# A change to a kernel

A Trainium2 kernel in Tile. Each change is traced through the code before it is run; then its result is given, and at the end why.

## The inputs

From the reference program:

~~~python
D_MODEL = 1024
BATCH = 1
SEQ = 512
DEPTH = 1
N_HEADS = 8
HEAD_DIM = 64
D_ATT = N_HEADS * HEAD_DIM
IDX_HEADS = 8
IDX_DIM = 32
TOPK_MAX = 256
Q_BLOCK = 128
D_RNN = 1024
RNN_BLOCKS = 16
RNN_BW = D_RNN // RNN_BLOCKS
CONV_W = 4
LRU_C = 8.0
D_FF = 2816
EPS = 1e-6
SPLITS = (D_ATT, HEAD_DIM, HEAD_DIM, IDX_HEADS * IDX_DIM, IDX_DIM, IDX_HEADS,
          D_RNN, D_RNN, D_MODEL, D_MODEL)
N_IN = sum(SPLITS)
kernel_name = "hybrid_dsa_rglru_macaron"
_drawn_inputs = setup_inputs
def setup_inputs(seed: int = 0) -> dict:
    key = jax.random.key(seed)
    ks = jax.random.split(key, 24)
    f32 = jnp.float32
    def w(k, shape, fan_in):
        return jax.random.normal(k, shape, f32) * (fan_in ** -0.5)
    def gain(k, shape):
        return 1.0 + 0.01 * jax.random.normal(k, shape, f32)
    u = jax.random.uniform(ks[13], (DEPTH, D_RNN), f32, minval=0.9, maxval=0.999)
    a0 = u ** (1.0 / LRU_C)
    lam = jnp.log(a0) - jnp.log1p(-a0)
    return {
        "x": jax.random.normal(ks[0], (BATCH, SEQ, D_MODEL), f32),
        "ffn1_norm": gain(ks[1], (DEPTH, D_MODEL)),
        "ffn1_wg": w(ks[2], (DEPTH, D_MODEL, D_FF), D_MODEL),
        "ffn1_wu": w(ks[3], (DEPTH, D_MODEL, D_FF), D_MODEL),
        "ffn1_wd": w(ks[4], (DEPTH, D_FF, D_MODEL), D_FF),
        "mix_norm": gain(ks[5], (DEPTH, D_MODEL)),
        "w_in": w(ks[6], (DEPTH, D_MODEL, N_IN), D_MODEL),
        "conv_w": w(ks[7], (DEPTH, CONV_W, D_RNN), CONV_W),
        "conv_b": 0.01 * jax.random.normal(ks[8], (DEPTH, D_RNN), f32),
        "rg_wa": w(ks[9], (DEPTH, RNN_BLOCKS, RNN_BW, RNN_BW), RNN_BW),
        "rg_ba": 0.01 * jax.random.normal(ks[10], (DEPTH, D_RNN), f32),
        "rg_wx": w(ks[11], (DEPTH, RNN_BLOCKS, RNN_BW, RNN_BW), RNN_BW),
        "rg_bx": 0.01 * jax.random.normal(ks[12], (DEPTH, D_RNN), f32),
        "rg_lam": lam,
        "w_att_proj": w(ks[14], (DEPTH, D_ATT, D_MODEL), D_ATT),
        "w_rnn_proj": w(ks[15], (DEPTH, D_RNN, D_MODEL), D_RNN),
        "w_out": w(ks[16], (DEPTH, D_MODEL, D_MODEL), D_MODEL),
        "ffn2_norm": gain(ks[17], (DEPTH, D_MODEL)),
        "ffn2_wg": w(ks[18], (DEPTH, D_MODEL, D_FF), D_MODEL),
        "ffn2_wu": w(ks[19], (DEPTH, D_MODEL, D_FF), D_MODEL),
        "ffn2_wd": w(ks[20], (DEPTH, D_FF, D_MODEL), D_FF),
        "final_norm": gain(ks[21], (D_MODEL,)),
    }
def setup_inputs(seed=0):
    import zlib
    import numpy as np
    out = dict(_drawn_inputs(seed))
    spreads = {}
    factors = {'ffn1_norm': 8.0,
     'mix_norm': 7.183,
     'conv_b': 12.101,
     'rg_ba': 64.0,
     'rg_bx': 64.0,
     'ffn2_norm': 55.463,
     'final_norm': 30.109}
    for name, (base, spread) in spreads.items():
        noise = np.random.default_rng([zlib.crc32(name.encode()), seed]).standard_normal(out[name].shape)
        drawn = base * np.exp(spread * noise) if base else spread * noise
        out[name] = __import__('jax').numpy.asarray(drawn.astype(out[name].dtype))
    for name, factor in factors.items():
        out[name] = (out[name] * factor).astype(out[name].dtype)
    return out
~~~

## The kernel

This version passes the check below. Parts that the changes do not touch are left out, as marked.

~~~python
from contextlib import ExitStack
import numpy as np
import concourse.bass as bass
import concourse.tile as tile
from concourse import mybir
from concourse._compat import with_exitstack
from concourse.masks import make_identity
F32 = mybir.dt.float32
F32R = mybir.dt.float32r
AF = mybir.ActivationFunctionType
ALU = mybir.AluOpType
P = 128
S = 512
D = 1024
KD = D // P
DFF = 2816
KF = DFF // P
NH = 8
HD = 64
TOPK = 128
QB = 128
NQ = S // QB
EPS = 1e-6
NEG = -3.0e38
TAKEN = -3.4e38
SPLIT = -3.2e38
ENGINES = {mybir.EngineType.PE, mybir.EngineType.DVE, mybir.EngineType.Activation, mybir.EngineType.Pool, mybir.EngineType.SP}
EARLY, LATE, SLACK, HEADS = 0.3, 1.0, 1.5, 4
AHEAD, GATELAG = 5, 8.0
SLACKI = 2.5
GROUP = 2
AS = 3
SLOTS = 60
RAWS = 3
QLAG = 10.0
WARM = 8
HS = S // 2
LEAD = 4
PLAIN, PAIRS, TAIL = 6, 8, 3
DIRECT = 4
SUMS_FROM, SUMS_TO, SUMS_LEFT = 8, 60, 8
ORDER = """
i0 i1 k0 v0 e0 e1 q0 q1 x0 x1 x2 x3 g0 a0 x4 g1 g2 q2 q3 g3 r2 r3
x5 a1 x6 r4 g4 x7 a2 g5 g6 r5 r6 g7 a3 a4 a5 r7 a6 a7 R0 R1 R2 R3
R4 R5 R6 A0 A1 A2 A3 A4 A5 R7 A6 A7 O0 O1 O2 O3 O4 O5 O6 O7
"""
V_G1, V_GM, V_G2, V_GF = 0, 8, 16, 24
V_CW, V_CB, V_BA, V_BX, V_LAM = 32, 64, 72, 80, 88
NV = 96
class Plan:
    HOP = {"PE": 0.2, "DVE": 0.12, "ACT": 0.12, "POOL": 0.15, "SP": 0.0, "DMA": 0.0}
    SAME = 0.08
    def __init__(self):
        self.clear()
    def clear(self):
        self.time = dict.fromkeys(("PE", "DVE", "ACT", "POOL", "SP", "DMA"), 0.0)
        self.ready, self.read, self.writer, self.table = {}, {}, {}, None
        self.live = {}
    def seen(self, name, by):
        writer = self.writer.get(name)
        if writer is None:
            return -1.0
        return self.ready[name] + ((0.0 if by == "PE" else self.SAME) if writer == by else self.HOP[writer])
    def engine(self, which, engine):
        return Planned(self, which, engine)
    def add(self, which, cost, outs, ins):
        start = self.time[which]
        for i in ins:
            start = max(start, self.seen(i.name, which))
        for o in outs:
            start = max(start, self.ready.get(o.name, -1.0), self.read.get(o.name, -1.0))
        end = self.time[which] = start + cost
        for i in ins:
            self.read[i.name] = max(end, self.read.get(i.name, 0.0))
        for o in outs:
            self.ready[o.name], self.writer[o.name] = end, which
    def copy(self, out, src, by="SP"):
        size = int(np.prod(out.shape)) * 4
        self.add(by, 0.65, (), (src,))
        if out.shape[0] == P:
            for n in (self.ready, self.read):
                self.time[by] = max(self.time[by], n.get(out.name, 0.0))
        self.time["DMA"] = max(self.time["DMA"], self.time[by]) + size / 3.4e5
        self.writer[out.name] = "DMA"
        self.ready[out.name] = self.read[src.name] = self.time["DMA"] + (3.0 if out.shape[0] == P else QLAG)
    def take(self, tag, tile):
        self.live.setdefault(tag, {})[tile.name] = False
        return tile
    def drop(self, *tiles):
        for held in self.live.values():
            for t in tiles:
                if t.name in held:
                    held[t.name] = True
    def free(self, tag, bufs):
        held, now = self.live.setdefault(tag, {}), self.time["PE"]
        for n in [n for n, dropped in held.items() if dropped and self.read.get(n, 0.0) + 0.2 < now]:
            del held[n]
        return bufs - len(held)
class Planned:
    TABLES = {"Exp": "exp", "Tanh": "exp", "Silu": "silu", "Sqrt": "sqrt", "Sigmoid": "sigmoid"}
    def __init__(self, plan, which, engine):
        self.plan, self.which, self.engine = plan, which, engine
    def cost(self, name, aps, args, summed):
# ... lines 104 to 110 left out
        if self.which == "ACT":
            table = self.TABLES.get(next((a.name for a in args if isinstance(a, AF)), None))
            held = self.plan.table
            same = not table or table == held or (table == "exp" and "Tanh" in str(args) and held in ("sigmoid", "silu"))
            self.plan.table = held if same else table
            load = 0.0 if same else 1.3
# ... lines 117 to 119 left out
        if self.which == "DVE":
            fast = name in ("tensor_scalar", "tensor_copy") and all(bass.MemoryType.PSUM not in str(a.space) for a in aps)
            more = 0.06 * any(a.shape[-1] == 1 for a in aps[1:]) + 0.09 * (aps[0].shape[0] < P)
            if name == "max":
# ... lines 124 to 127 left out
    def dma_start(self, out, src, **kw):
        self.plan.copy(out, src, self.which)
        return self.engine.dma_start(out, src, **kw)
    def __getattr__(self, name):
        call = getattr(self.engine, name)
        def emit(*args, **kw):
            given = list(args) + list(kw.values())
            aps = [a for a in given if hasattr(a, "space")]
            outs = aps[:1] + ([kw["accum_out"]] if "accum_out" in kw else [])
            if name == "tensor_tensor_reduce":
                outs.append(args[-1])
            self.plan.add(self.which, self.cost(name, aps, given, "accum_out" in kw), outs, aps[1:])
            return call(*args, **kw)
        return emit
@with_exitstack
def hybrid_kernel(ctx, tc, xt, vec, w1u, w1d, wm, wki, wrg, watt, wrnn, wout, w2u, w2d, gf, out):
    nc = tc.nc
    plan = Plan()
    V, A = plan.engine("DVE", nc.vector), plan.engine("ACT", nc.scalar)
    G, T = plan.engine("POOL", nc.gpsimd), plan.engine("PE", nc.tensor)
    Q = plan.engine("SP", nc.sync)
    const = ctx.enter_context(tc.tile_pool(name="const", bufs=1))
    resid = ctx.enter_context(tc.tile_pool(name="resid", bufs=1))
    big = ctx.enter_context(tc.tile_pool(name="big", bufs=SLOTS))
    ptp = ctx.enter_context(tc.tile_pool(name="ptp", bufs=1))
    raw = ctx.enter_context(tc.tile_pool(name="raw", bufs=RAWS))
    wsp = ctx.enter_context(tc.tile_pool(name="wsp", bufs=3))
    tmp = ctx.enter_context(tc.tile_pool(name="tmp", bufs=4))
    patt = ctx.enter_context(tc.tile_pool(name="patt", bufs=3))
    small = ctx.enter_context(tc.tile_pool(name="small", bufs=4))
    psp = ctx.enter_context(tc.tile_pool(name="psp", bufs=4, space=bass.MemoryType.PSUM))
    scr = ctx.enter_context(tc.tile_pool(name="scr", bufs=1, space=bass.MemoryType.DRAM))
# ... lines 160 to 162 left out
    def nm(s):
        cnt[0] += 1
        return f"{s}_{cnt[0]}"
    def slot(dt=F32, name="s"):
        return plan.take("slot", big.tile([P, S], dt, tag="slot", name=nm(name)))
    def work(name="t", cols=S):
        return plan.take("tmp", tmp.tile([P, cols], F32, tag="tmp", name=nm(name)))
    def awork(name="a"):
        return patt.tile([P, S], F32, tag="att", name=nm(name))
    def psum(tag="mm"):
        return psp.tile([P, S], F32, tag=tag, name=nm(tag))
    def psaux():
        return psum("aux")
    vt = const.tile([P, NV], F32, name="vt")
    x = [resid.tile([P, S], F32, name=f"x{k}") for k in range(KD)]
    ident = const.tile([P, P], F32, name="ident")
    mean = const.tile([P, P], F32, name="mean")
    epst = const.tile([P, 1], F32, name="epst")
    acc = resid.tile([P, S], F32, name="acc")
    rstd = resid.tile([P, S], F32, name="rstd")
    def col(base, k):
        return vt[:, base + k:base + k + 1]
    WMAX = KD * P
    def wtiles(cols):
        r = raw.tile([P, WMAX], F32, tag="raw", name=nm("wr"))[:, :cols]
        h = wsp.tile([P, WMAX], F32R, tag="wh", name=nm("wh"))[:, :cols]
        l = wsp.tile([P, WMAX], F32R, tag="wl", name=nm("wl"))[:, :cols]
        return r, h, l
    def wsplit(r, h, l):
        A.activation(h, r, AF.Copy)
        V.tensor_sub(l, r, f(h))
    def wload(src, cols):
        r, h, l = wtiles(cols)
        Q.dma_start(r, src)
        wsplit(r, h, l)
        return h, l
    def mm3(ps, w, c, y, start, stop):
        h, l = w
        yh, yl = y
        T.matmul(ps, h[:, c], yh, start=start, stop=False)
        T.matmul(ps, h[:, c], yl, start=False, stop=False)
        T.matmul(ps, l[:, c], yh, start=False, stop=stop)
    def gemm(ps, w, ys, ks, first=True, last=True, m=P, since=0, upto=None):
        n = len(ks)
        for i, k in list(enumerate(ks))[since:upto]:
            mm3(ps, w, slice(i * m, (i + 1) * m), ys[k], first and i == 0, last and i == n - 1)
    def split(src, h, l):
        A.activation(h, src, AF.Copy)
        V.tensor_sub(l, src, f(h))
    def square(k, sq, E):
        if E is A:
            A.activation(sq, x[k], AF.Square)
        else:
            E.tensor_mul(sq, x[k], x[k])
    def norm_sum(k):
        if k == 0:
            square(k, acc, A)
        else:
            sq = work("sq")
            square(k, sq, A)
            V.tensor_add(acc, acc, sq)
            plan.drop(sq)
    def norm_tile(k, g, sums=True):
        if sums:
            norm_sum(k)
        yh, yl = slot(F32R, "yh"), slot(F32R, "yl")
        A.activation(yh, x[k], AF.Copy, scale=col(g, k))
        V.scalar_tensor_tensor(yl, x[k], col(g, k), f(yh), op0=ALU.mult, op1=ALU.subtract)
        return yh, yl
    def waits(which, *tiles, aux=0, att=0, slots=0, key=None, mm=0, tmps=0, late=LATE):
        return which, tiles, aux, att, slots, key, mm, tmps, late
    def norm_steps(*sums, blocks=range(NQ)):
        pc, n = psaux(), len(blocks)
        for i, a in enumerate(sums):
            if i:
                yield waits("PE", a)
            for j, b in enumerate(blocks):
                T.matmul(pc[:, j * QB:(j + 1) * QB], a[:, b * QB:(b + 1) * QB], mean, start=i + j == 0,
                         stop=i == len(sums) - 1 and j == n - 1)
        yield waits("ACT", pc)
        sd = small.tile([P, NQ], F32, tag="st", name=nm("sd"))[:, :n]
        A.activation(sd, pc.rearrange("p (b c) -> p b c", c=QB)[:, :n, 0], AF.Sqrt, bias=epst)
        yield waits("DVE", sd)
        rs = small.tile([P, NQ], F32, tag="m8", name=nm("rs"))[:, :n]
# ... lines 247 to 251 left out
        yield waits("ACT", pb)
        A.activation(rstd[:, blocks[0] * QB:(blocks[-1] + 1) * QB], pb, AF.Copy)
    def norm_rest(steps):
        for _ in steps:
            pass
    lo, hi = slice(0, HS), slice(HS, S)
    class Blocks:
        def __init__(self, a11, a12, a21, a22):
            self.a11, self.a12, self.a21, self.a22 = a11, a12, a21, a22
            self.s1, self.s2, self.s3, self.s4 = (scr.tile([P, S], F32, name=nm("scr")) for _ in range(4))
        def stages(self):
            plain, adds = nc.gpsimd.dma_start, lambda o, i: nc.gpsimd.dma_start(o, i, accum_op=ALU.add)
            return [
                [(nc.sync.dma_start, self.s1, self.a21), (nc.sync.dma_start, self.s3, self.a21)],
                [(adds, self.s1, self.a22), (adds, self.s3, self.a11)],
                [(plain, self.s2, self.s1)],
                [(adds, self.s2, self.a11)],
                [(plain, self.s4, self.s2)],
                [(adds, self.s4, self.a12)],
            ]
    def sums_in_turn(blocks):
        lists, groups = [b.stages() for b in blocks], []
        for n in range(len(lists) + 10):
            groups.append([t for u, l in enumerate(lists) if 0 <= n - u <= 10 and (n - u) % 2 == 0 for t in l[(n - u) // 2]])
        return groups
    def moving_operands(g):
        moving.update((n, []) for n in ("n11", "b21", "t2", "t1", "r", "q", "n22"))
        held = []
        for k in ("pth", "ptl"):
            t = ptp.tile([P, NQ * S], F32R, tag=k, name=nm("cm"))
            held.extend(t[:, i * S:(i + 1) * S] for i in range(NQ))
        def rounded(name, src, sign=1.0):
            o = held.pop(0) if len(held) else slot(F32R, "cm")
            moving[name].append(o)
            A.activation(o[:, lo], src, AF.Copy, scale=sign)
            return o, src
        def moved(name, src, soon=False):
            o, _ = rounded(name, src)
            if soon:
                V.tensor_sub(o[:, hi], src, f(o[:, lo]))
                return
            A.activation(o[:, hi], src, AF.Copy, scale=-1.0)
            G.dma_start(o[:, hi], src, accum_op=ALU.add)
        def negated(o, src):
            V.scalar_tensor_tensor(o[:, hi], src, -1.0, f(o[:, lo]), op0=ALU.mult, op1=ALU.subtract)
        for j in range(KD // 2):
            a, b = slot(F32, "ca"), slot(F32, "cb")
            if j % 2 == 0:
                rs, qs = awork("cr"), slot(F32, "cq")
            r, q = (t[:, (lo, hi)[j % 2]] for t in (rs, qs))
            for o, k in ((a, j), (b, j + KD // 2)):
                V.scalar_tensor_tensor(o, x[k], col(g, k), rstd, op0=ALU.mult, op1=ALU.mult)
            n11 = rounded("n11", a[:, lo], -1.0)
            n22 = rounded("n22", b[:, hi], -1.0)
            V.tensor_sub(r, a[:, hi], b[:, hi])
            V.tensor_sub(a[:, hi], a[:, hi], a[:, lo])
            moved("b21", b[:, lo])
            yield
            negated(*n11)
            V.tensor_sub(a[:, lo], b[:, hi], a[:, hi])
            V.tensor_sub(q, b[:, lo], a[:, lo])
            moved("t1", a[:, hi], j == KD // 2 - 1)
            moved("t2", a[:, lo], j == KD // 2 - 1)
            yield
            negated(*n22)
            moved("r", r)
            moved("q", q)
            yield
    def ffn_act(pg, pu):
        tg, tu = work("tg"), slot(F32, "h")
        V.tensor_mul(tg, pg, rstd)
        A.activation(tg, tg, AF.Silu)
        V.tensor_mul(tu, pu, rstd)
        V.tensor_mul(tu, tu, tg)
        return tu
    def weight_blocks(wu, n0):
        H = KD // 2 * P
        got = []
        for w in range(KF - n0 - DIRECT):
            u, v = (wu[n0 + DIRECT + w // 2 * 2 + i, w % 2] for i in range(2))
            got.append(Blocks(u[:, :H], u[:, H:], v[:, :H], v[:, H:]))
        return got
    class W:
        pass
    def ffn_up(y, wu, n0, hs, g, waiting=(), given=(), ahead=None, blocks=None):
        H = KD // 2 * P
        f0 = n0 + DIRECT
        count = KF - f0
        ws = [W() for _ in range(count)] if blocks else []
        for w, o in enumerate(ws):
            o.j = w % 2
        direct = [(n, j) for n in range(n0, f0) for j in range(2)]
        raws, split_, sums, gates = list(given), [], [], []
        def source(i):
            p, w = stream[i]
            b = blocks[w]
            return {1: b.a11, 2: b.a12, 3: b.s4, 4: b.a22, 5: b.s1, 6: b.s2, 7: b.s3}[p]
        def fetch():
            n = len(raws)
            if n < len(direct):
                r = raw.tile([P, WMAX], F32, tag="raw", name=nm("wr"))
                Q.dma_start(r, wu[direct[n]])
                raws.append(r)
            elif blocks and 2 * (n - len(direct)) < len(stream):
                r = raw.tile([P, WMAX], F32, tag="raw", name=nm("wr"))
                for i in range(2):
                    Q.dma_start(r[:, i * H:(i + 1) * H], source(2 * (n - len(direct)) + i))
                raws.append(r)
        def prepare_direct():
            r = raws[len(split_)]
            h, l = (wsp.tile([P, WMAX], F32R, tag=t, name=nm(t)) for t in ("wh", "wl"))
            split_.append((h, l))
            A.activation(h, r, AF.Copy)
            yield
            V.tensor_sub(l, r, f(h))
# ... lines 367 to 379 left out
        def together(*steps):
            steps = list(steps)
            while steps:
                for i in list(steps):
                    try:
                        next(i)
                    except StopIteration:
                        steps.remove(i)
        def load(w):
            o = W()
            n, o.j = f0 + w // 2 * 2, w % 2
            o.first = n
            o.x = raw.tile([P, WMAX], F32, tag="raw", name=nm("wr"))
            o.s1, o.s3, o.a22 = (slot(F32, t) for t in ("s1", "s3", "a22"))
            u, v = wu[n, o.j], wu[n + 1, o.j]
            Q.dma_start(o.x, u)
            Q.dma_start(o.s1, v[:, :H])
            Q.dma_start(o.s3, v[:, :H])
            Q.dma_start(o.a22, v[:, H:])
            ws.append(o)
            yield
            G.dma_start(o.s1, v[:, H:], accum_op=ALU.add)
            G.dma_start(o.s3, u[:, :H], accum_op=ALU.add)
        stream = []
# ... lines 404 to 409 left out
        def add_weights(i):
            p, w = stream[i] if i < len(stream) else (0, 0)
            o = ws[w]
            if p == 6:
                o.s2 = slot(F32, "s2")
                V.tensor_add(o.s2, o.s1, o.x[:, :H])
            if p == 3:
                o.s4 = slot(F32, "s4")
                V.tensor_add(o.s4, o.s2, o.x[:, H:])
        def prepare(i):
            if blocks:
                if i % 2 == 0:
                    units.append([wsp.tile([P, WMAX], F32R, tag=t, name=nm(t)) for t in ("wh", "wl")])
# ... lines 423 to 431 left out
            if i % 2 == 0:
                units.append([wsp.tile([P, WMAX], F32R, tag=t, name=nm(t)) for t in ("wh", "wl")])
# ... lines 434 to 458 left out
        def joined(o, t):
            V.tensor_add(o, t[:, lo], t[:, hi])
# ... lines 461 to 501 left out
        def wide_step(i):
# ... lines 503 to 505 left out
            if done:
                p, o, first = done[0], ws[done[1]], ws[done[1] - 1]
                copies(p, o)
                if p in (2, 3):
                    reads(p, o, first)
            if i + LEAD < len(stream):
                prepare(i + LEAD)
            if done and p not in (2, 3):
                reads(p, o, first)
            for t in ready:
                A.activation(t, t, AF.Silu)
        def results(i):
            p, w = stream[i]
            o = ws[w]
            if p == 1:
# ... lines 521 to 547 left out
        with tc.manual_schedule(engines=ENGINES):
# ... lines 549 to 551 left out
            operands, norm = moving_operands(g), norm_steps(acc)
            for d, (n, j) in enumerate(direct):
                sums.append(psum(("aux", "mm")[n % 2]))
                if d == 1:
                    norm_rest(norm)
                    hs.extend(ffn_act(*p) for p in waiting)
                gemm(sums[d], split_[d], y, range(KD), last=False, upto=KD // 2)
                steps = [results_direct(d - 1)] if d else []
                if d + 2 < len(direct):
# ... lines 561 to 566 left out
                if d == 0:
                    for _ in range(3):
                        next(norm)
                if blocks:
                    pass
                elif d in (4, 6):
                    load_ = load(len(ws))
                if d >= 4 and not blocks:
                    next(load_, None)
                if d > 1:
                    next(operands, None)
                gemm(sums[d], split_[d], y, range(KD), first=False, since=KD // 2)
                if d > 1:
                    next(operands, None)
            for _ in operands:
                pass
            for i in range(len(stream)):
                products(i)
                if not i:
                    together(results_direct(len(direct) - 1))
                if blocks:
                    wide_step(i)
                elif i:
                    results(i - 1)
                if i + LEAD < len(stream):
                    if not blocks:
                        prepare(i + LEAD)
                elif not ahead or i + LEAD - len(stream) < PLAIN - f0:
                    halve(hs, f0 + i + LEAD - len(stream))
                if ahead:
                    ahead(i - len(stream))
                if i % 14 == 12 and i // 14 < f0:
                    halve(hs, i // 14)
                if blocks:
                    if i % 14 == 3:
                        next_sums()
                    continue
                if i % 7 == 1 and len(ws) < count:
                    load_ = load(len(ws))
                next(load_, None)
            if blocks:
                wide_step(len(stream))
            else:
                results(len(stream) - 1)
    def halve(hs, n):
        if type(hs[n]) is not tuple:
            hh, hl = slot(F32R, "hh"), slot(F32R, "hl")
            split(hs[n], hh, hl)
            hs[n] = hh, hl
    class Down:
        pass
    def down_blocks(wd):
        part = lambda b, j: wd[b * (PAIRS // 2) + j // 2][:, j % 2 * S:(j % 2 + 1) * S]
        return [Blocks(*(part(b, j) for b in range(4))) for j in range(PAIRS)]
    def block_down(hs, wd, sums, blocks=None):
        d = Down()
# ... lines 623 to 626 left out
        steps += [(7, j) for j in range(PAIRS)] + [("D", 1, k) for k in (4, 5)] + [(4, j) for j in range(PAIRS)]
        index = {s: i for i, s in enumerate(steps)}
        tasks = {}
        def task(i, *fs):
            tasks.setdefault(i, []).extend(fs)
        def block(b, j):
            i, half = b * (PAIRS // 2) + j // 2, j % 2 * S
            return wd[i][:, half:half + S]
        units, turned, ra, raws, s3, ones = {}, {}, {}, {}, {}, {}
        def source(i):
            if steps[i][0] == "D":
                _, h, k = steps[i]
                return wd[2 * PAIRS + h * (PLAIN // 2) + k // 2][:, k % 2 * S:(k % 2 + 1) * S]
            p, j = steps[i]
            b = blocks[j]
            return {1: b.a11, 2: b.a12, 3: b.s4, 4: b.a22, 5: b.s1, 6: b.s2, 7: b.s3}[p]
        def load_pair(i):
            raws[i] = raw.tile([P, WMAX], F32, tag="raw", name=nm("wr"))
            for n in range(2):
                Q.dma_start(raws[i][:, n * S:(n + 1) * S], source(i + n))
        def split_pair(i):
            units[i // 2] = [wsp.tile([P, WMAX], F32R, tag=t, name=nm(t)) for t in ("wh", "wl")]
            wsplit(raws.pop(i), *units[i // 2])
        def fetch(key, i):
            def load():
                raws[key] = raw.tile([P, WMAX], F32, tag="raw", name=nm("wr"))
                Q.dma_start(raws[key], wd[i])
            return load
        def unit(i, src):
            def split_():
                if i % 2 == 0:
                    units[i // 2] = [wsp.tile([P, WMAX], F32R, tag=t, name=nm(t)) for t in ("wh", "wl")]
                wsplit(src(), *(t[:, i % 2 * S:(i % 2 + 1) * S] for t in units[i // 2]))
            return split_
        a = lambda j: hs[PLAIN + 2 * j]
        b = lambda j: hs[PLAIN + 2 * j + 1]
        def differences(j):
            def subs():
                if j % 2 == 0:
                    ra[j // 2] = slot(F32, "cr")
                V.tensor_sub(ra[j // 2][:, (lo, hi)[j % 2]], a(j)[:, hi], b(j)[:, hi])
                V.tensor_sub(a(j)[:, hi], a(j)[:, hi], a(j)[:, lo])
            return subs
        SRC = {1: lambda j: a(j)[:, lo], 5: lambda j: a(j)[:, hi], 6: lambda j: a(j)[:, lo], 3: lambda j: b(j)[:, hi],
               7: lambda j: ra[j // 2][:, (lo, hi)[j % 2]], 4: lambda j: a(j)[:, lo], 2: lambda j: b(j)[:, lo]}
        def operand(p, j, soon):
            def make():
                o, src = slot(F32R, "cm"), SRC[p](j)
                turned[p, j] = o
                sign = -1.0 if p in (1, 3) else 1.0
                A.activation(o[:, lo], src, AF.Copy, scale=sign)
                if sign < 0:
                    V.scalar_tensor_tensor(o[:, hi], src, -1.0, f(o[:, lo]), op0=ALU.mult, op1=ALU.subtract)
                elif soon:
                    V.tensor_sub(o[:, hi], src, f(o[:, lo]))
                else:
                    A.activation(o[:, hi], src, AF.Copy, scale=-1.0)
                    G.dma_start(o[:, hi], src, accum_op=ALU.add)
            return make
        def moved_operand(i, p, j):
            if p == 1:
                task(j, differences(j))
            before = {1: 6, 6: 6, 7: i - j - 1, 4: i - index[3, j]}.get(p, 5)
            if p == 6:
                task(i - before - 1, lambda j=j: V.tensor_sub(a(j)[:, lo], b(j)[:, hi], a(j)[:, hi]))
            if p == 4:
                task(i - before - 1, lambda j=j: V.tensor_sub(a(j)[:, lo], b(j)[:, lo], a(j)[:, lo]))
            task(i - before, operand(p, j, p != 4))
        used = []
        assert len(steps) % 2 == 0
        for i, st in enumerate(steps):
# ... lines 698 to 718 left out
            elif p == 7:
                src = lambda j=j: s3[j]
            else:
                src = lambda j=j: sums[j]
            if p == 5:
                def base(j=j):
                    Q.dma_start(sums[j], block(2, j))
                def add(j=j):
                    G.dma_start(sums[j], block(3, j), accum_op=ALU.add)
                task(3 * j // 2 + 2, base)
                task(3 * j // 2 + 4, add)
            if p == 7:
                def base(j=j):
                    s3[j] = slot(F32, "s3")
                    Q.dma_start(s3[j], block(2, j))
                def add(j=j):
                    G.dma_start(s3[j], block(0, j), accum_op=ALU.add)
                task(i - 27, base)
                task(i - 25, add)
            if p == 6:
                def one(j=j):
                    ones[j] = work("a1")
                    Q.dma_start(ones[j], block(0, j))
                def second(j=j):
                    V.tensor_add(sums[j], sums[j], ones[j])
# ... lines 744 to 746 left out
                def fourth(j=j):
                    G.dma_start(sums[j], block(1, j), accum_op=ALU.add)
# ... lines 749 to 751 left out
        used.sort()
        for n, (first, last, key, i) in enumerate(used):
            at = first - 5
            if n >= RAWS:
# ... lines 756 to 758 left out
        def tasks_at(i):
            for t in tasks.pop(i, ()):
                t()
        d.steps, d.index, d.tasks, d.tasks_at, d.units, d.turned = steps, index, tasks, tasks_at, units, turned
        return d
    ADDS = {1: [(0, 0, -1)], 5: [(1, 1, 1)], 6: [(1, 0, -1)], 3: [(1, 0, -1)], 7: [(1, 1, 1)], 2: [(0, 0, 1)], 4: [(0, 1, 1)]}
    CHAIN = {6: 1, 7: 1, 4: 1, 3: 5}
# ... lines 766 to 771 left out
    WS = [wtiles(KD * P) for _ in range(3)]
    WP = [psum() for _ in range(3)]
# ... lines 774 to 776 left out
    CH = 2
    for k in range(KD):
        if k:
            Q.dma_start(x[k], xt[k])
        if k % CH == 0:
            c = slice(k * P, (k + CH) * P)
            for i in range(3):
                (nc.scalar if i and not k else Q).dma_start(WS[i][0][:, c], wsrc[i][:, c])
    warm = small.tile([P, 1], F32, tag="st", name="warm")
    A.activation(warm, epst, AF.Silu)
    AH = [ptp.tile([P, NQ * S], F32, tag=k, name=nm("ahead")) for k in ("pth", "ptl")]
    AH = [t[:, i * WMAX:(i + 1) * WMAX] for t in AH for i in range(2)]
    for r, src in zip(AH, (w1u[1, 1], w1u[2, 0], w1u[2, 1], w1u[3, 0])):
        Q.dma_start(r, src)
    def given(r):
        h, l = (wsp.tile([P, WMAX], F32R, tag=t, name=nm(t)) for t in ("wh", "wl"))
        wsplit(r, h, l)
        return h, l
    y = []
    for k in range(KD):
        y.append(norm_tile(k, V_G1, False))
        if k % CH == 0:
            c = slice(k * P, (k + CH) * P)
            for r, h, l in WS:
                wsplit(r[:, c], h[:, c], l[:, c])
        for i in range(3):
            mm3(WP[i], WS[i][1:], slice(k * P, (k + 1) * P), y[k], k == 0, k == KD - 1)
    pu, w = psum(), given(AH[0])
    for k in range(KD):
        norm_sum(k)
    gemm(pu, w, y, range(KD))
    hs = []
    sums = []
    d1 = block_down(hs, w1d, sums)
    ffn_up(y, w1u, 2, hs, V_G1, ((WP[0], WP[1]), (WP[2], pu)), AH[1:], d1.tasks_at)
    BLOCKS2U = weight_blocks(w2u, 0)
    BLOCKS2D = down_blocks(w2d)
    sum_groups, sums_done = sums_in_turn(BLOCKS2U + BLOCKS2D), [0]
    def next_sums():
        if sums_done[0] < len(sum_groups):
            for move, o, s_ in sum_groups[sums_done[0]]:
                move(o, s_)
            sums_done[0] += 1
    cc = const.tile([P, 8], F32, name="cc")
    hb = vt[:, V_BX:V_BX + 8]
    def decay():
        zt = slot(F32, "zt")
        z, e, s_, s2 = (zt[:, 8 * i:8 * i + 8] for i in range(4))
        lam = vt[:, V_LAM:V_LAM + 8]
        A.activation(z, lam, AF.Abs)
        A.activation(e, z, AF.Exp, scale=-1.0)
        yield
        V.tensor_scalar(z, e, 2.0, None, op0=ALU.add)
        V.reciprocal(z, z)
        V.tensor_mul(s_, e, z)
        V.tensor_mul(s2, s_, s_)
        V.memset(cc, 1.0 / 17)
        for d in (15, 13, 11, 9, 7, 5, 3, 1):
# ... lines 835 to 837 left out
        yield
        V.tensor_mul(cc, cc, s_)
        V.tensor_scalar(z, lam, -1.0, 0.0, op0=ALU.mult, op1=ALU.max)
        V.scalar_tensor_tensor(cc, cc, 2.0, z, op0=ALU.mult, op1=ALU.add)
# ... lines 842 to 849 left out
    def columns(job):
        return 4 if job[0] == "A" else KD, 40 if job[0] == "k" else P
    def mixer_fetch():
        if len(mixer_raws) < len(jobs):
            job = jobs[len(mixer_raws)]
            n, m = columns(job)
            r = raw.tile([P, WMAX], F32, tag="raw", name=nm("wr"))
            Q.dma_start(r[:, :n * m], kinds[job[0]](int(job[1:])))
            mixer_raws.append(r)
    def mixer_begin():
        if len(mixer_begun) < len(jobs):
            n, m = columns(jobs[len(mixer_begun)])
            r = mixer_raws[len(mixer_begun)]
            h, l = (wsp.tile([P, WMAX], F32R, tag=t, name=nm(t)) for t in ("wh", "wl"))
            if m == P:
                A.activation(h[:, :n * P], r[:, :n * P], AF.Copy)
            else:
                v = lambda t, w: t[:, :n * w].rearrange("p (k c) -> p k c", c=w)
                rv, hv = v(r, m), v(h, P)
                A.activation(hv[:, :, 0:m], rv, AF.Copy)
                A.activation(hv[:, :, m:64], rv[:, :, 0:64 - m], AF.Copy)
            mixer_begun.append((r, h, l))
    def mixer_prepare():
        if len(mixer_ws) < len(mixer_begun):
            n, m = columns(jobs[len(mixer_ws)])
            r, h, l = mixer_begun[len(mixer_ws)]
            if m == P:
                V.tensor_sub(l[:, :n * P], r[:, :n * P], f(h[:, :n * P]))
            else:
                v = lambda t, w: t[:, :n * w].rearrange("p (k c) -> p k c", c=w)
                rv, hv = v(r, m), v(h, P)
                V.tensor_sub(hv[:, :, 64:64 + m], rv, f(hv[:, :, 0:m]))
            mixer_ws.append((h, l))
    y, banks1 = [], {}
    steps, index, last = d1.steps, d1.index, len(d1.steps) - TAIL
    def chain1(p, m):
        key = CHAIN.get(p, p), m // 2
        if key not in banks1:
            banks1[key] = psum("aux" if p == 2 else "mm")
        return banks1[key][:, (lo, hi)[m % 2]]
    def products1(i, ms=range(KD // 2)):
        h, l = (t[:, i % 2 * S:(i % 2 + 1) * S] for t in d1.units[i // 2])
        if steps[i][0] == "D":
            _, half, k = steps[i]
            hh, hl = hs[k]
            for m in ms:
                if k == 0:
                    banks1["D", half, m] = psum("aux")
                c, o = slice(m * P, (m + 1) * P), banks1["D", half, m]
                T.matmul(o, h[:, c], hh, start=k == 0, stop=False)
                T.matmul(o, h[:, c], hl, start=False, stop=False)
# ... lines 901 to 904 left out
        for m in ms:
            starts = p in (1, 2, 5) and j == 0 and m % 2 == 0
            o, c, opens = chain1(p, m), slice(m * P, (m + 1) * P), dict(skip_group_check=True)
            T.matmul(o, h[:, c], t[:, lo], start=starts, stop=False, **opens)
            T.matmul(o, h[:, c], t[:, hi], start=False, stop=False, **opens)
            T.matmul(o, l[:, c], t[:, lo], start=False, stop=j == PAIRS - 1, **opens)
    def result1(p, m, s_, half, sign):
        r = x[half * KD // 2 + m][:, (lo, hi)[s_]]
        V.scalar_tensor_tensor(r, chain1(p, m), 0.5 * sign, r, op0=ALU.mult, op1=ALU.add)
    def results1(i):
        st = steps[i]
        if st[0] == "D":
            if st[2] == PLAIN - 1:
                for m in range(KD // 2):
                    r = x[st[1] * KD // 2 + m]
                    V.scalar_tensor_tensor(r, banks1["D", st[1], m], 0.5, r, op0=ALU.mult, op1=ALU.add)
        elif st[1] == PAIRS - 1:
            for a in ADDS[st[0]]:
                for m in range(KD // 2):
                    result1(st[0], m, *a)
    def norm_round(k, c):
        if c == hi:
            y.append((slot(F32R, "yh"), slot(F32R, "yl")))
        sq = work("sq")
        A.activation(sq[:, c], x[k][:, c], AF.Square)
        A.activation(y[k][0][:, c], x[k][:, c], AF.Copy, scale=col(V_GM, k))
        yield
        V.scalar_tensor_tensor(y[k][1][:, c], x[k][:, c], col(V_GM, k), f(y[k][0][:, c]), op0=ALU.mult, op1=ALU.subtract)
        V.tensor_add(acc[:, c], acc[:, c], sq[:, c])
# ... lines 934 to 945 left out
    with tc.manual_schedule(engines=ENGINES):
# ... lines 947 to 949 left out
        for i in range(last):
            if i == 0:
                for k in ("pth", "ptl"):
                    t = ptp.tile([P, NQ * S], F32, tag=k, name=nm("sm"))
# ... lines 954 to 990 left out
    plan.live = {}
# ... lines 992 to 995 left out
    def aux():
        return plan.take("aux", psaux())
    def main():
        return plan.take("mm", psum())
    def att(name):
        return plan.take("att", awork(name))
# ... lines 1002 to 1004 left out
        which, tiles, na, nt, ns, key, nm, nw, late = item[0]
# ... lines 1006 to 1017 left out
    def advance(items, item):
        try:
            item[0] = next(item[1])
            return True
        except StopIteration:
            items.remove(item)
            return False
# ... lines 1025 to 1077 left out
    def top_keys():
        for _ in range(1, NQ):
# ... lines 1080 to 1084 left out
            for r in range(TOPK // 8):
                m8 = small.tile([P, 8], F32, tag="m8", name=nm("m8"))
# ... lines 1087 to 1092 left out
    def head(qb, half, j, out, before):
# ... lines 1094 to 1098 left out
        KH, KL = KV
# ... lines 1100 to 1106 left out
        st = small.tile([P, 4], F32, tag="st", name=nm("st"))
# ... lines 1108 to 1128 left out
        if not out:
            out["n"] = 0
            for k in ("pth", "ptl"):
                out[k] = ptp.tile([P, NQ * S], F32R, tag=k, name=nm(k)).rearrange("p (b c) -> p b c", c=S)
        pth, ptl = out["pth"], out["ptl"]
        c = slice(j * QB, (j + 1) * QB)
        p3 = pt[:, :nk].rearrange("p (b c) -> p b c", c=QB)
        A.activation(pth[:, :qb + 1, c], p3, AF.Copy)
# ... lines 1137 to 1144 left out
        for b in range(qb + 1):
            T.matmul(po, vvv[:, b, :], pth[:, b, :], start=b == 0, stop=False)
            T.matmul(po, vvv[:, b, :], ptl[:, b, :], start=False, stop=b == qb)
        if qb == NQ - 1 and half:
            plan.drop(VV[0])
        yield waits("ACT", po, att=1)
# ... lines 1151 to 1162 left out
    def tick():
        for item in list(follow):
            while due(item) and advance(follow, item):
                pass
        moved = True
        while moved:
            moved = False
            heads = sum(i[2] for i in active)
            if todo and ready >= {"QS", "index"} and todo[0][0] in AM and heads < HEADS:
                qb, half, j = todo.pop(0)
                n = qb * 2 + half - 1
# ... lines 1174 to 1178 left out
    def idle():
        plan.time["PE"] += 3 * S / 2.4e3
        idles.append(1)
        assert len(idles) < 500, [(i[0], i[1]) for i in follow + active]
        tick()
    idles = []
    lasts, starts_ = {}, {}
    def run_jobs():
# ... lines 1187 to 1189 left out
        for i, job in enumerate(jobs):
            ys, then = uses[job[0]](int(job[1:]))
            n, m = columns(job)
            follow.extend([None, start()] for start in starts_.get(i, ()))
            while plan.free("mm", 4) < 1:
                idle()
            ps = main()
            for k in range(n):
                if m == P:
                    mm3(ps, ws[i], slice(k * P, (k + 1) * P), ys[k], k == 0, k == n - 1)
                else:
                    if k:
                        T.matmul(ps[:m, :], ws[i][0][:, k * P:k * P + m], ys[k][1], start=False, stop=False)
                    T.matmul(ps[:64 + m, :], ws[i][0][:, k * P:k * P + 64 + m], ys[k][0], start=k == 0, stop=k == n - 1)
                    if not k:
                        T.matmul(ps[:m, :], ws[i][0][:, k * P:k * P + m], ys[k][1], start=False, stop=False)
                if k == 1:
                    mixer_begin()
                if k == 2:
                    n_sums = (len(sum_groups) - SUMS_LEFT) * (i - SUMS_FROM) // (SUMS_TO - SUMS_FROM)
                    while sums_done[0] < min(n_sums, len(sum_groups) - SUMS_LEFT):
                        next_sums()
                if k == 3:
                    mixer_prepare()
                    mixer_fetch()
                if k == n - 1:
                    ws[i] = None
                    for pair in lasts.get(i, ()):
                        plan.drop(*pair)
                    follow.append([waits("DVE", ps), then(ps)])
                tick()
        while follow:
            idle()
    wi = const.tile([P, NQ * 8], F32, name="wi")
    KI = slot(F32R, "KI")
    QI = []
    for k in ("pth", "ptl"):
        q = ptp.tile([P, NQ * S], F32R, tag=k, name=nm("QI"))
        QI.extend(q[:, j * S:(j + 1) * S] for j in range(4))
    KV, VV, QS = [], [], []
    gates, ATT, rnn, hrec, RN, SGR, SGA, M, MS, y2 = [], [], [], [], [], [], [], [], [], []
    YN = []
# ... lines 1232 to 1250 left out
    def index_query(t):
        def then(ps):
# ... lines 1253 to 1262 left out
            for j in range(4):
                q = QI[4 * t + j]
                for g, src in enumerate((qh, ql, qh, ql)):
                    yield waits("PE", src)
                    Q.dma_start(f(q[32 * g:32 * g + 32, :]), f(src[32 * j:32 * j + 32, :]))
# ... lines 1268 to 1286 left out
    def key_value(ps):
# ... lines 1288 to 1292 left out
        KH, KL = slot(F32R, "KH"), slot(F32R, "KL")
# ... lines 1294 to 1296 left out
        for b in range(NQ):
            T.transpose(pv[:, b * 64:(b + 1) * 64], kv[64:128, b * QB:(b + 1) * QB], ident[64:128, 64:128])
        for o in (slice(0, 64), slice(64, 128)):
            A.activation(KH[o, :], kv[0:64, :], AF.Copy)
        yield waits("ACT", pv)
# ... lines 1302 to 1390 left out
    GK, GC = (2 / np.pi) ** 0.5, 0.044715
# ... lines 1392 to 1423 left out
        def then(ps):
            yield waits("DVE" if early else "ACT", ps, slots=1, **({"key": "norm"} if early else {}))
            sg = slot(F32, "sg")
            SG.append(sg)
            if early:
                V.tensor_mul(sg, ps, rstd)
                yield waits("ACT", sg)
                A.activation(sg, sg, AF.Tanh, scale=0.5)
            else:
                A.activation(sg, ps, AF.Tanh, scale=0.5)
            plan.drop(ps)
        return then
    def merge_rnn(ps):
        m = SGR.pop(0)
        yield waits("DVE", m)
        V.scalar_tensor_tensor(m, m, 1.0, ps, op0=ALU.add, op1=ALU.mult)
        plan.drop(ps)
        M.append(m)
        if len(M) == KD:
            for r in RN:
                plan.drop(*r)
# ... lines 1445 to 1459 left out
    def output(t):
        def then(ps):
            V.scalar_tensor_tensor(x[t], ps, 0.5, x[t], op0=ALU.mult, op1=ALU.add)
            plan.drop(ps)
            yield waits("ACT", x[t], slots=2, tmps=1)
            y2.append(norm_tile(t, V_G2))
        return then
    class Late:
        def __init__(self, got):
            self.got = got
        def __getitem__(self, k):
            while len(self.got()) <= k:
                idle()
            return self.got()[k]
    AT = []
    def split_attention():
        while active or todo:
            yield waits("SP")
        for at in ATT:
            yield waits("ACT", at, slots=2)
            h, l = slot(F32R, "ath"), slot(F32R, "atl")
            A.activation(h, at, AF.Copy)
            yield waits("DVE", h)
            V.tensor_sub(l, at, f(h))
            plan.drop(at)
            AT.append((h, l))
# ... lines 1486 to 1507 left out
    with tc.manual_schedule(engines=ENGINES):
# ... lines 1509 to 1513 left out
    def turn(k):
        if k == 0:
            for t in ("pth", "ptl"):
                xr.append(ptp.tile([P, NQ * S], F32, tag=t, name=nm("xr")).rearrange("p (m c) -> p m c", m=2))
        ps = psum("mm")
        for m in range(NQ):
            T.transpose(ps[:, m * QB:(m + 1) * QB], x[k][:, m * QB:(m + 1) * QB], ident)
        for h in range(2):
            A.activation(xr[h][:, :, k * P:(k + 1) * P], ps[:, h * HS:(h + 1) * HS].rearrange("p (m c) -> p m c", m=2), AF.Copy)
    banks = {}
    def chain(p, m):
        key = CHAIN.get(p, p), m
        if key not in banks:
            banks[key] = psum("aux" if p == 2 else "mm")
        return banks[key]
# ... lines 1529 to 1549 left out
    def rows(m, half):
        return xr[m // 2][:, m % 2, half * S:(half + 1) * S]
# ... lines 1552 to 1566 left out
    def gains():
        for half in range(2):
            gb.append(slot(F32, "gb"))
            Q.dma_start(gb[-1], gf[half * S:(half + 1) * S].partition_broadcast(P))
    st_ = lambda name, tag: small.tile([P, 4], F32, tag=tag, name=nm(name))
    def squares(m, half, ss, E=A):
        sq, r = work("sq"), rows(m, half)
        if E is A:
            A.activation(sq, r, AF.Square, accum_out=ss)
        else:
            V.tensor_tensor_reduce(sq, r, r, 1.0, 0.0, ALU.mult, ALU.add, ss)
    norms = {}
    def norm_first(m, half):
        ss = norms[m] = st_("ss", "st")
        squares(m, half, ss[:, 0:1])
        V.tensor_scalar(ss[:, 1:2], ss[:, 0:1], 1.0 / D, EPS, op0=ALU.mult, op1=ALU.add)
    def norm_second(m, half):
        squares(m, half, norms[m][:, 2:3])
        norm_root(m)
    def norm_root(m):
        ss = norms[m]
        A.activation(ss[:, 3:4], ss[:, 2:3], AF.Sqrt, scale=1.0 / D, bias=ss[:, 1:2])
        rs = norms[m] = st_("rs", "m8")
        V.reciprocal(rs[:, 0:1], ss[:, 3:4])
    def weighted(m):
        r = rows(m, 0)
        V.tensor_mul(r, r, gb[0])
    def scaled(m, E=Q):
        rs, o = norms[m][:, 0:1], [slot(F32, "o") for _ in range(2)]
        A.activation(o[0], rows(m, 0), AF.Copy, scale=rs)
        E.dma_start(out[m * QB:(m + 1) * QB, :S], o[0])
        V.scalar_tensor_tensor(o[1], rows(m, 1), rs, gb[1], op0=ALU.mult, op1=ALU.mult)
        Q.dma_start(out[m * QB:(m + 1) * QB, S:], o[1])
# ... lines 1600 to 1611 left out
    with tc.manual_schedule(engines=ENGINES):
# ... lines 1613 to 1639 left out
def _tiles(w, kt, m=P):
    k, n = w.shape
    return w.reshape(kt, P, n // m, m).transpose(2, 1, 0, 3).reshape(n // m, P, kt * m)
def _cols(v):
    return v.reshape(-1, KD, P).transpose(2, 0, 1).reshape(P, -1)
def _layout(i):
    def blocks(d):
        t = d[0].reshape(KF, P, 2, S)
        pairs = t[PLAIN:].reshape(PAIRS // 2, 2, 2, P, 2, S).transpose(4, 2, 0, 3, 1, 5).reshape(2 * PAIRS, P, 2 * S)
        plain = t[:PLAIN].reshape(PLAIN // 2, 2, P, 2, S).transpose(3, 0, 2, 1, 4).reshape(PLAIN, P, 2 * S)
        return np.concatenate([pairs, plain])
# ... lines 1651 to 1675 left out
def kernel(**inputs):
    import concourse.bacc as bacc
    from concourse.bass_utils import run_bass_kernel_spmd as run
    arrays = {k: np.ascontiguousarray(v) for k, v in _layout({k: np.asarray(v) for k, v in inputs.items()}).items()}
    nc = bacc.Bacc("TRN2", target_bir_lowering=False, num_devices=1)
    args = [nc.dram_tensor(k, v.shape, mybir.dt.from_np(v.dtype), kind="ExternalInput").ap() for k, v in arrays.items()]
    args.append(nc.dram_tensor("out", (S, D), F32, kind="ExternalOutput").ap())
    with tile.TileContext(nc) as tc:
        hybrid_kernel(tc, *args)
    r = run(nc, [arrays], core_ids=[0])
    return r.results[0]["out"][None]
~~~

## The check

Each version is built for the chip and then run in the instruction-level simulator with its race detector on. The run must end, and the outputs must be finite and agree with the reference within bounds. A version can fail by a data race, a semaphore race, a deadlock, NaN or inf, wrong values, a read of memory that it has not written, or a refusal by the build. The simulator fills memory that was never written with NaN and refuses most reads of bytes that still belong to an earlier tile. Tile gives a tile its slot at its first write; tiles of one tag take their slots in the order in which the code first writes them, while other ready work may be reordered; a deadlock over slots is found when the kernel is built.

## Change 1, to the kernel above

~~~diff
--- before.py
+++ after.py
@@ -26,7 +26,7 @@
 SPLIT = -3.2e38
 ENGINES = {mybir.EngineType.PE, mybir.EngineType.DVE, mybir.EngineType.Activation, mybir.EngineType.Pool, mybir.EngineType.SP}
 EARLY, LATE, SLACK, HEADS = 0.3, 1.0, 1.5, 4
-AHEAD, GATELAG = 5, 8.0
+AHEAD, GATELAG = 8, 12.0
 SLACKI = 2.5
 GROUP = 2
 AS = 3
@@ -38,11 +38,11 @@
 LEAD = 4
 PLAIN, PAIRS, TAIL = 6, 8, 3
 DIRECT = 4
-SUMS_FROM, SUMS_TO, SUMS_LEFT = 8, 60, 8
+SUMS_FROM, SUMS_TO, SUMS_PART = 7, 60, 0.78
 ORDER = """
 i0 i1 k0 v0 e0 e1 q0 q1 x0 x1 x2 x3 g0 a0 x4 g1 g2 q2 q3 g3 r2 r3
 x5 a1 x6 r4 g4 x7 a2 g5 g6 r5 r6 g7 a3 a4 a5 r7 a6 a7 R0 R1 R2 R3
-R4 R5 R6 A0 A1 A2 A3 A4 A5 R7 A6 A7 O0 O1 O2 O3 O4 O5 O6 O7
+R4 R5 R6 R7 A0 A1 A2 A3 A4 A5 A6 A7 O0 O1 O2 O3 O4 O5 O6 O7
 """
 V_G1, V_GM, V_G2, V_GF = 0, 8, 16, 24
 V_CW, V_CB, V_BA, V_BX, V_LAM = 32, 64, 72, 80, 88
@@ -262,7 +262,7 @@
         def stages(self):
             plain, adds = nc.gpsimd.dma_start, lambda o, i: nc.gpsimd.dma_start(o, i, accum_op=ALU.add)
             return [
-                [(nc.sync.dma_start, self.s1, self.a21), (nc.sync.dma_start, self.s3, self.a21)],
+                [(plain, self.s1, self.a21), (plain, self.s3, self.a21)],
                 [(adds, self.s1, self.a22), (adds, self.s3, self.a11)],
                 [(plain, self.s2, self.s1)],
                 [(adds, self.s2, self.a11)],
@@ -270,10 +270,9 @@
                 [(adds, self.s4, self.a12)],
             ]
     def sums_in_turn(blocks):
-        lists, groups = [b.stages() for b in blocks], []
-        for n in range(len(lists) + 10):
-            groups.append([t for u, l in enumerate(lists) if 0 <= n - u <= 10 and (n - u) % 2 == 0 for t in l[(n - u) // 2]])
-        return groups
+        lists = [b.stages() for b in blocks]
+        return [t for n in range(len(lists) + 10) for u, l in enumerate(lists)
+                if 0 <= n - u <= 10 and (n - u) % 2 == 0 for t in l[(n - u) // 2]]
     def moving_operands(g):
         moving.update((n, []) for n in ("n11", "b21", "t2", "t1", "r", "q", "n22"))
         held = []
@@ -598,8 +597,7 @@
                 if i % 14 == 12 and i // 14 < f0:
                     halve(hs, i // 14)
                 if blocks:
-                    if i % 14 == 3:
-                        next_sums()
+                    sums_until(SUMS_PART + (1 - SUMS_PART) * min(1.0, i / (0.9 * len(stream))))
                     continue
                 if i % 7 == 1 and len(ws) < count:
                     load_ = load(len(ws))
@@ -793,29 +791,37 @@
         wsplit(r, h, l)
         return h, l
     y = []
-    for k in range(KD):
-        y.append(norm_tile(k, V_G1, False))
-        if k % CH == 0:
-            c = slice(k * P, (k + CH) * P)
-            for r, h, l in WS:
-                wsplit(r[:, c], h[:, c], l[:, c])
+    pu = psum()
+    with tc.manual_schedule(engines=ENGINES):
+        for k in range(KD):
+            y.append(norm_tile(k, V_G1, False))
+            if k % CH == 0:
+                c = slice(k * P, (k + CH) * P)
+                for r, h, l in WS:
+                    wsplit(r[:, c], h[:, c], l[:, c])
+            for i in range(3 if k < KD - CH else 0):
+                mm3(WP[i], WS[i][1:], slice(k * P, (k + 1) * P), y[k], k == 0, False)
+            if k >= KD // 2:
+                norm_sum(k - KD // 2)
         for i in range(3):
-            mm3(WP[i], WS[i][1:], slice(k * P, (k + 1) * P), y[k], k == 0, k == KD - 1)
-    pu, w = psum(), given(AH[0])
-    for k in range(KD):
-        norm_sum(k)
-    gemm(pu, w, y, range(KD))
+            for k in range(KD - CH, KD):
+                mm3(WP[i], WS[i][1:], slice(k * P, (k + 1) * P), y[k], False, k == KD - 1)
+            if not i:
+                w = given(AH[0])
+        for k in range(KD // 2, KD):
+            norm_sum(k)
+        gemm(pu, w, y, range(KD))
     hs = []
     sums = []
     d1 = block_down(hs, w1d, sums)
     ffn_up(y, w1u, 2, hs, V_G1, ((WP[0], WP[1]), (WP[2], pu)), AH[1:], d1.tasks_at)
     BLOCKS2U = weight_blocks(w2u, 0)
     BLOCKS2D = down_blocks(w2d)
-    sum_groups, sums_done = sums_in_turn(BLOCKS2U + BLOCKS2D), [0]
-    def next_sums():
-        if sums_done[0] < len(sum_groups):
-            for move, o, s_ in sum_groups[sums_done[0]]:
-                move(o, s_)
+    sum_moves, sums_done = sums_in_turn(BLOCKS2U + BLOCKS2D), [0]
+    def sums_until(part):
+        while sums_done[0] < part * len(sum_moves):
+            move, o, s_ = sum_moves[sums_done[0]]
+            move(o, s_)
             sums_done[0] += 1
     cc = const.tile([P, 8], F32, name="cc")
     hb = vt[:, V_BX:V_BX + 8]
@@ -1205,10 +1211,9 @@
                         T.matmul(ps[:m, :], ws[i][0][:, k * P:k * P + m], ys[k][1], start=False, stop=False)
                 if k == 1:
                     mixer_begin()
-                if k == 2:
-                    n_sums = (len(sum_groups) - SUMS_LEFT) * (i - SUMS_FROM) // (SUMS_TO - SUMS_FROM)
-                    while sums_done[0] < min(n_sums, len(sum_groups) - SUMS_LEFT):
-                        next_sums()
+                step = (i + k / n - SUMS_FROM) / (SUMS_TO - SUMS_FROM)
+                if k % 2:
+                    sums_until(SUMS_PART * min(step, 1.0))
                 if k == 3:
                     mixer_prepare()
                     mixer_fetch()
~~~

### Trace

1. The hunks in order:
   - `AHEAD, GATELAG` go from 5, 8.0 to 8, 12.0.
   - `SUMS_LEFT` becomes `SUMS_PART = 0.78`, and `SUMS_FROM` becomes 7.
   - In `ORDER`, `R7` moves before `A0`.
   - The first stage of `Blocks.stages` moves from the SP queue to the Pool queue (DRAM tiles s1, s3).
   - `sums_in_turn` returns a flat list of moves instead of groups.
   - `ffn_up` with blocks calls `sums_until` at every i.
   - The opening FFN part goes under `manual_schedule`, with k = 6, 7 taken last and `norm_sum` moved (WP banks, `pu`, acc, tags wh, wl, tmp, slot).
   - `run_jobs` calls `sums_until` at odd k.

2. Opening part, PSUM. `WP` holds three "mm" tiles and `pu = psum()` is the fourth of bufs=4, as before. For k = 0..5, each WP[i] gets `mm3(..., k == 0, False)`. The tail then gives k = 6 with start False, and k = 7 with stop True. Each bank sees k = 0..7 once, with one start and one stop. The groups lie in different banks, so the Trainium skill's warning about two open groups sharing a zero region is not met. `gemm(pu, ...)` keeps its own start and stop.

3. Does every PE read have its operand written earlier in engine order? Columns k, k+1 are split at even k (0, 2, 4, 6) into `WS[i][1:]`. Matmuls for k = 5 use the split made at k = 4, and the tail uses the split made at k = 6. `y[k]` is appended before its use. The order of the writes closes this.

4. Can the fixed order deadlock over wh/wl (bufs=3)? WS takes three. `given(AH[0])` comes after the tail of i = 0, so the fourth wh needs WS[0]'s h, whose last reader is the k = 7 matmul just emitted. PE reaches that matmul without waiting for `given`. ACT waits for it there, while PE goes on to WP[1] and WP[2], whose operands ACT wrote earlier. DVE's subtract follows ACT. There is no cycle.

5. Next, acc and tmp. At k = 4 `norm_sum(0)` writes acc through `square(k, acc, A)`. k = 5, 6, 7 add tiles 1..3, and the last loop adds 4..7. All eight squares enter once, before `norm_steps(acc)` in `ffn_up`. Each `sq` is written by ACT and read by DVE in the same order, so the four tmp buffers turn over. y takes 16 of 60 slots. DMA loads of x, WS and AH are issued before the block.

6. Names. `sums_until` is defined after the first `ffn_up` call. That call passes no `blocks`, so the branch is not entered. The later call runs after the definition. Printed uses of `next_sums`, `sum_groups` and `SUMS_LEFT` are all replaced.

7. Count the moves. There are 18 up blocks (22 - 4) and 8 down blocks, 26 in all, each with 2+2+1+1+1+1 = 8 moves: 208. Turns n = 0..9 hold 2,2,4,4,5,5,6,6,7,7 = 48. Turns 10..25 hold 8 each, reaching 176. The rest hold 6,6,4,4,3,3,2,2,1,1 = 32. The total agrees.

8. Is a sum read before it is written? Old code: 28 turns by the end of the mixer, so block 17 (turn 27) was complete. New code: there are 64 jobs. Step is negative up to the early part of job 7, which issues nothing, and reaches 1 at job 60. Moves issued are then the first integer not below 162.24, which is 163. That is turns 0..23 (160) plus three of turn 24. Turn 24 begins with u = 14, its last stage. So blocks 0..14 are complete, and 15, 16, 17 are not. The question is real.

9. Block 15 ends at move 169, block 16 at 177, block 17 at 183. In `ffn_up`, `sums_until` gives 208·(0.78 + 0.22·i/113.4) = 162.24 + 0.4035·i. Those moves are issued by about i = 17, 36 and 51. The stream has 126 entries; its construction is left out, but `if i % 7 == 1 and len(ws) < count: load_ = load(len(ws))` in the other mode shows seven entries per block in block order. Block 15 is then used near i = 98 or later, 16 and 17 near 112 or later. Three raw buffers of two entries and LEAD = 4 cannot prefetch fifty entries. The margin holds.

10. Down blocks u = 18..25: s1 and s3 end at turn u+2, at most 27, so by move 182 (i ≈ 49). s2 ends at turn 31, move 202, i ≈ 99. s4 of the last ends at move 208. At i = 113 the target is 207.84, so move 208 is issued there. `ahead(i - len(stream))` then stands at -13, while the first loads are at -9. Nothing is read unwritten on the printed lines.

11. Order between moves. Stage 0 is now a Pool plain copy and stage 1 an accumulating add onto the same DRAM tile. The Trainium skill says DMAs through one engine are not ordered, and an accumulate beside another access loses writes, so a completion wait is required. These are tiles from `scr`, whose dependencies Tile tracks; `[(plain, self.s2, self.s1)]` followed by an add to s2 was already such a Pool pair. HWDGE fetches wait likewise. A DRAM-to-DRAM plain copy without cast is legal from Pool.

12. Can the Pool queue deadlock? For its data, a sum move waits only on earlier sum moves. Pool's `accum_op` moves for operands behind them are delayed, not trapped. The skill's 65,535-per-engine limit concerns SP and ACT queues; these moves are [128, 512], and the same shape already ran from Pool.

13. `R7` before `A0`. `merge_rnn` pops SGR in order and works in place on that tile. At the eighth M it drops RN, which lowers slot use. R0 already needs all of RN. `merge_att` is partly left out; having all M ready before A0 only adds readiness.

14. `AHEAD` and `GATELAG`. Their uses fall in left-out lines. Emission is gated by `plan.free` counts for printed tags, and `idle` asserts fewer than 500 idles. Greater lookahead could press on slots; no printed line shows a failure.

15. Weighing: no fault follows from the printed lines. The riskiest new access is the late fetch of blocks 15..17, which are unfinished when the second FFN begins; it is closed by `sums_until(SUMS_PART + (1 - SUMS_PART) * min(1.0, i / (0.9 * len(stream))))`, which issues them dozens of steps ahead. What doubt is left lies in the unseen use of `AHEAD`, where a slot deadlock would be the likeliest fault. The forecast is a pass.

Verdict before the run: it passes the check (chance of passing: 79 in 100).

### Result

The version passed the check. It also gave the right result on a Trainium2 chip.

## Why change 1 passed

A near version deadlocked:

~~~text
DeadlockException: Deadlock detected!
Tile wh_33_282 (needed by I-284, InstActivation from kernel.py::140) is waiting for a slot of tag 'wh' of pool 'wsp' (bufs=3); all of that tag's slots are held by wh_3_117, wh_6_120, wh_9_123.
Tile wr_52_372 (needed by I-373, InstDMACopy from kernel.py::130) is waiting for a slot of tag 'raw' of pool 'raw' (bufs=3); all of that tag's slots are held by wr_42_341, wr_43_343, wr_44_345.
If the tiles on a line above must be live at the same time, raise bufs= for their tag or give some of them another tag.
  line 1685, in kernel: with tile.TileContext(nc) as tc:
~~~

From that version to this one:

~~~diff
--- before.py
+++ after.py
@@ -800,9 +800,12 @@
                 for r, h, l in WS:
                     wsplit(r[:, c], h[:, c], l[:, c])
-            for i in range(3):
-                mm3(WP[i], WS[i][1:], slice(k * P, (k + 1) * P), y[k], k == 0, k == KD - 1)
+            for i in range(3 if k < KD - CH else 0):
+                mm3(WP[i], WS[i][1:], slice(k * P, (k + 1) * P), y[k], k == 0, False)
             if k >= KD // 2:
                 norm_sum(k - KD // 2)
-            if k == KD - 2:
+        for i in range(3):
+            for k in range(KD - CH, KD):
+                mm3(WP[i], WS[i][1:], slice(k * P, (k + 1) * P), y[k], False, k == KD - 1)
+            if not i:
                 w = given(AH[0])
         for k in range(KD // 2, KD):
~~~

The easiest place to break is the fixed engine order in the opening block. `wh` has three slots, held by the three `WS` tiles until PE's k = 7 matmuls have read them. `w = given(AH[0])` writes a fourth `wh` from ACT.

In the near version, `given` stood at `if k == KD - 2:`, so at k = 6. ACT then had to get past that write before reaching `norm_tile(7, ...)`, which writes `y[7]`. PE's k = 7 matmuls need `y[7]`, and only they release a `WS` slot. This is a cycle. The message names `wh_33_282`, waiting for `wh_3_117`, `wh_6_120` and `wh_9_123`, likely the three `WS` tiles. The `raw` line is likely the same stall further on.

In this version all eight `norm_tile` calls and all splits come before `for k in range(KD - CH, KD)`, and `if not i:` puts `given` after WP[0]'s last matmul. ACT waits there for a matmul whose operands ACT and DVE have already been given to write, and PE goes on without needing `given`. The rule comes from the message and the code: under a fixed order, a write that waits for a slot must not precede, on its engine, an operand that the slot's last reader needs.

The near version's deadlock gives no program; the passing version ran correctly on the chip.

The trace in hindsight. Step 4 decided it: `given` follows WP[0]'s tail and every operand of that tail is written earlier in engine order, which is exactly what the near version lacked. Its words "whose operands ACT wrote earlier" are too wide: `V.tensor_sub` and `V.scalar_tensor_tensor` write the low parts on DVE, also before `given`'s subtract.

Step 9, "about i = 17, 36 and 51": the loop issues move m once the target exceeds m - 1, so moves 169, 177 and 183 go at i = 15, 35 and 49. Step 10, "by move 182 (i ≈ 49)": turn 27 ends at move 188, issued at i = 62. Also "i ≈ 99" is 97, and move 208 goes at i = 111, not "there" (i = 113). Step 10's "p = 4, the only reader of s4" is false: `source` has `3: b.s4` and `4: b.a22`, so p = 3 reads s4, and its place in `steps` is not printed. The margins survive: move 208 goes at i = 111, and the loads come at i = 117 or later.

Steps 9 and 10 rested on left-out stream and `block_down` lines, step 13 partly on the unseen job operands. The doubt in step 14 over `AHEAD` is settled for this run.

To carry over. When loads or splits move into a `manual_schedule` block, take each write that needs a fourth slot of a three-slot tag and check that whatever the last reader of the slot to be freed needs from that write's engine, directly or through another engine, is emitted earlier on it.
